# A change to a kernel

A Trainium2 kernel in Tile. Each change is traced through the code before it is run; then its result is given, and at the end why.

## The inputs

From the reference program:

~~~python
D_MODEL = 1024
BATCH = 1
SEQ = 128
DEPTH = 2
DEC_BATCH = 1
DEC_SEQ = 512
PAST_LEN = 256
GRID_W = 64
N_MIXERS = 2
N_NA_LAYERS = (DEPTH + 1) // 2
N_SSM_LAYERS = DEPTH // 2
NA_HEADS = 16
HEAD_DIM = D_MODEL // NA_HEADS
ATTN_SCALE = HEAD_DIM ** -0.5
WIN_R = 8
WIN_C = 16
Q_BLOCK_C = 16
KEY_BLOCK_C = 2 * WIN_C
ATTN_Q_BLOCK = 128
SSM_GROUP = 16
SSM_GROUPS = D_MODEL // SSM_GROUP
SSM_STATE = 64
N_DIR = 2
D_FF = -(-8 * D_MODEL // (3 * 256)) * 256
N_MOD = 6
EPS = 1e-6
kernel_name = "hybrid_natten_s5_diffusion_step"
~~~

The reference program's inputs, by name, type and shape:

~~~text
x_prompt: float32 [1, 128, 1024]
x_sample: float32 [1, 512, 1024]
cache_k: float32 [1, 1, 256, 16, 64]
cache_v: float32 [1, 1, 256, 16, 64]
state_ssm_re: float32 [1, 1, 2, 64, 64]
state_ssm_im: float32 [1, 1, 2, 64, 64]
c: float32 [1, 1024]
c_ctx: float32 [1024]
norm_mix: float32 [2, 1024]
norm_ffn: float32 [2, 1024]
ada_w: float32 [2, 1024, 6144]
ada_b: float32 [2, 6144]
na_w_qkv: float32 [1, 1024, 3072]
na_w_o: float32 [1, 1024, 1024]
na_q_gain: float32 [1, 64]
na_k_gain: float32 [1, 64]
na_rpb: float32 [1, 16, 15, 31]
ssm_lambda_re: float32 [1, 2, 64, 64]
ssm_lambda_im: float32 [1, 2, 64, 64]
ssm_log_step: float32 [1, 2, 64]
ssm_b_re: float32 [1, 2, 64, 64, 16]
ssm_b_im: float32 [1, 2, 64, 64, 16]
ssm_c_re: float32 [1, 2, 64, 16, 64]
ssm_c_im: float32 [1, 2, 64, 16, 64]
ssm_d: float32 [1, 1024]
ssm_w_glu: float32 [1, 1024, 2048]
ffn_w1: float32 [2, 1024, 2816]
ffn_w3: float32 [2, 1024, 2816]
ffn_w2: float32 [2, 2816, 1024]
~~~

## The kernel

This version passes the check below. Parts that the changes do not touch are left out, as marked.

~~~python
import itertools
import math
from contextlib import ExitStack
import numpy as np
import concourse.bass as bass
import concourse.tile as tile
from concourse import mybir
from concourse.masks import make_identity
F32 = mybir.dt.float32
F32R = mybir.dt.float32r
BF16 = mybir.dt.bfloat16
F16 = mybir.dt.float16
I32 = mybir.dt.int32
AF = mybir.ActivationFunctionType
ALU = mybir.AluOpType
AX = mybir.AxisListType
PSUM = bass.MemoryType.PSUM
DRAM = bass.MemoryType.DRAM
P = 128
D = 1024
KT = D // P
NTOK = 640
HALF = 320
NCTX = 128
HEADS = 16
HD = 64
NPAIR = HEADS // 2
PAST = 256
DFF = 2816
FT = DFF // P
EPS = 1e-6
NEG = -1.0e30
GROUPS = 64
GC = 16
TC = 8
GT = P // GC
NST = 64
NCOL = 81
WROW = 82
NPW = 9
LS = 4
LOW = 200
MR = 5 * GC
LC = 16
LL = 64
MAGIC = 12582912.0
INV2PI = 1.0 / (2.0 * math.pi)
PI_A = 6.28125
PI_B = float(np.float32(np.uint32(int(np.float32(2 * math.pi - 6.28125).view(np.uint32)) & 0xFFFFF000).view(np.float32)))
PI_C = float(np.float32(2 * math.pi - PI_A - PI_B))
# ... lines 51 to 53 left out
FF_CHUNKS = (8, 8, 6)
BW = 2 * 648 + 16
NP = 96
SH, SC, GA = 0, 1, 2
KEY0 = (0, 64, 192, 256)
VT = {-1: (0,), 0: (1, 2), 1: (5, 6), 2: (6, 7), 3: (3, 4)}
BTYPE = (0, 1, 1, 2)
JOB = 40
FA, FB = 14, 26
WK = 5
NS = 2
AGE = 8
RATE = 6.1
OSP = (0, 2, 4)
RT = 1
PRE = 28
XO = (1, 3, 4, 5)
BLOCKS, GLU_BLOCKS, TMP = 8, 6, 6
HEAD = tuple((i, n) for n in ("wu", "v", "y", "Y", "x", "X") for i in range(2))
TURNS = (0, 1)
def tail_order(n, tail=4):
    r = [(m, h) for m in range(n - tail) for h in range(2)]
    return r + [(m, h) for h in range(2) for m in range(n - tail, n)]
def head_order(n, head=2):
    return [(m, h) for h in range(2) for m in range(head)] + [(m, h) for m in range(head, n) for h in range(2)]
def psplit(ap):
    v = ap.rearrange("p (t j) -> p t j", j=LC + LL)
    return ((0, v[:, :, 0:LC]), (1, v[:, :, LC:]))
class Kernel:
    def __init__(self, tc, a, o, dbg=None, stop=None):
        self.tc, self.nc, self.a, self.o, self.dbg, self.stop = tc, tc.nc, a, o, dbg or {}, stop
    def load_w(self, src, nk, eng=None):
        nc = self.nc
        raw = self.wraw.tile([P, KT, P], F32, tag="wraw", name="wraw")
        nc.sync.dma_start(raw[:, :nk, :], src)
        pool, tag = self.wsets[self.wi % len(self.wsets)]
        self.wi += 1
        wh = pool.tile([P, KT, P], F32R, tag="wh" + tag, name="wh")
        wl = pool.tile([P, KT, P], F32R, tag="wl" + tag, name="wl")
        nc.scalar.activation(wh[:, :nk, :], raw[:, :nk, :], AF.Copy)
        (eng or nc.vector).tensor_tensor(wl[:, :nk, :], raw[:, :nk, :], wh[:, :nk, :], op=ALU.subtract)
        return wh, wl
    def load_pair(self, src):
        self.ri += 1
        raw = self.wraws[self.ri % len(self.wraws)].tile([P, 2, KT * P], F32, tag="wraw", name="wraw")[:, :, : src.shape[2]]
        self.nc.sync.dma_start(raw, src)
        return raw
    def block(self):
        pool, tag = self.blocks[self.wi % len(self.blocks)]
        self.wi += 1
        return [pool.tile([P, 4 * P], F32R, tag=t + tag, name=t) for t in ("wh", "wl")]
    def split_w(self, src):
        parts = [[], []]
        for c in range(0, src.shape[1], 4 * P):
            n = min(4 * P, src.shape[1] - c)
            w = [t[:, :n] for t in self.block()]
            self.split(*w, src[:, c : c + n])
            for p, t in zip(parts, w):
                p.append(t.rearrange("p (k n) -> p k n", n=P))
        return parts
    def wpool(self, es, name, raw, sets):
        self.wraw = es.enter_context(self.tc.tile_pool(name=name + "r", bufs=raw, side="right", reuse_waits="tile"))
        p = es.enter_context(self.tc.tile_pool(name=name, bufs=1, side="right", reuse_waits="tile"))
        self.wsets = [(p, f"{name}{i}") for i in range(sets)]
        self.wi = 0
    def htiles(self, raw=False):
        tiles = [[self.hp.tile([P, 4 * 648], F32R, tag=tag, name=tag) for _ in range(2)] for tag in ("hh", "hl")]
        parts = [[t[k // 4][:, (k % 4) * 648 : (k % 4) * 648 + NTOK] for k in range(KT)] for t in tiles]
        return (parts, tiles) if raw else parts
    def btiles(self, n):
        parts = []
        for _ in range(2):
            t = [self.bp.tile([P, BW], F32R, tag="b", name="bt") for _ in range((n + 1) // 2)]
            parts.append([t[k // 2][:, (k % 2) * 648 : (k % 2) * 648 + NTOK] for k in range(n)])
        return parts
    def linear(self, ps, w, h, nk, c0, ks=None):
        for k in range(nk) if ks is None else ks:
            for i, (x, y) in enumerate(((0, 0), (0, 1), (1, 0))):
                self.nc.tensor.matmul(
                    ps, w[x][k // 4][:, k % 4, :] if isinstance(w[x], list) else w[x][:, k, :], h[y][k][:, c0 : c0 + HALF],
                    start=(k == 0 and i == 0), stop=(k == nk - 1 and i == 2),
                )
    def bank(self, name):
        self.bi = (self.bi + 1) % len(self.banks)
        pool = self.banks[self.bi]
        return pool.tile([P, HALF], F32, tag="aux" if pool is self.aux else "mm", name=name)
    def rstd(self, out, ms, dim):
        nc = self.nc
        t = self.npool.tile([P, HALF], F32, tag="rs", name="rs", bufs=1)
        nc.scalar.activation(out, ms, AF.Abs_reciprocal_sqrt, bias=self.eps, scale=1.0 / dim)
        nc.scalar.activation(t, out, AF.Square)
        nc.vector.scalar_tensor_tensor(t, ms, dim * EPS, t, op0=ALU.add, op1=ALU.mult)
        nc.vector.tensor_scalar(t, t, -0.5 / dim, 1.5, op0=ALU.mult, op1=ALU.add)
        nc.vector.tensor_tensor(out, t, out, op=ALU.mult)
    def later(self, which, ft, layer=1):
        with self.tc.issue_after(self.mark.ins):
            self.ada(layer, which, (ft,))
    def ada(self, layer, which, fts):
        nc = self.nc
        for ft in fts:
            raw = self.adap.tile([P, D], F32, tag="adaw", name="adaw", **self.adaw)
            nc.sync.dma_start(raw, self.a["ada"][layer, which * KT + ft])
            for cond in range(2):
                junk = self.adap.tile([P, D], BF16, tag="adaj", name="adaj", bufs=1)
                nc.vector.scalar_tensor_tensor(
                    junk, raw, 1.0, self.cs[:, cond, :], op0=ALU.mult, op1=ALU.mult,
                    accum_out=self.macc[:, layer, which, ft, cond : cond + 1],
                )
# ... lines 162 to 170 left out
    def modcol(self, layer, which, ft, cond):
        return self.mod[:, layer, which, ft, cond : cond + 1]
    def sumsq_add(self, half, m):
# ... lines 174 to 178 left out
        s = self.npool.tile([P, HALF], F32, tag="xr", name="sq", bufs=4)
# ... lines 180 to 182 left out
        else:
            ms = self.aux.tile([P, HALF], F32, tag="aux", name="ms")
# ... lines 185 to 188 left out
    def modulate(self, hi, lo, t, x, r, layer, sub, k, segs):
        nc = self.nc
        parts = [[v for _, v in segs(ap)] for ap in (hi, lo, t, x, r)]
        for (c, _), hi, lo, t, x, r in zip(segs(t), *parts):
            scale, shift = self.modcol(layer, 3 * sub + SC, k, c), self.modcol(layer, 3 * sub + SH, k, c)
            nc.vector.scalar_tensor_tensor(t, x, scale, r, op0=ALU.mult, op1=ALU.mult)
            self.turnstile = nc.scalar.activation(hi, t, AF.Identity, bias=shift)
            self.mark = nc.vector.scalar_tensor_tensor(lo, t, shift, hi, op0=ALU.add, op1=ALU.subtract)
    def split(self, hi, lo, x):
        self.nc.scalar.activation(hi, x, AF.Copy)
        self.mark = self.nc.vector.tensor_tensor(lo, x, hi, op=ALU.subtract)
    def residual(self, x, m, c0, ps, gate_which, layer):
        nc = self.nc
        xs = x[:, m, c0 : c0 + HALF]
        for (c, xi), (_, pi) in zip(psplit(xs), psplit(ps)):
            self.mark = nc.vector.scalar_tensor_tensor(
                xi, pi, self.modcol(layer, gate_which, m, c), xi, op0=ALU.mult, op1=ALU.add
            )
    def move(self, dst, src):
        self.nc.sync.dma_start(dst.bitcast(F32), src.bitcast(F32))
    def dump(self, name, ap):
        if name in self.dbg:
            self.nc.sync.dma_start(self.dbg[name], ap)
    def run(self):
        tc, nc, a = self.tc, self.nc, self.a
        with ExitStack() as es:
            pool = lambda name, bufs=1, **kw: es.enter_context(tc.tile_pool(name=name, bufs=bufs, **kw))
# ... lines 216 to 218 left out
            self.ident = cp.tile([P, P], F32, name="ident")
            make_identity(nc, self.ident)
            self.ones = cp.tile([P, P], F32, name="ones")
            nc.gpsimd.memset(self.ones, 1.0)
            self.eps = cp.tile([P, 1], F32, name="eps")
            nc.gpsimd.memset(self.eps, EPS)
            self.halfpi = cp.tile([P, 1], F32, name="halfpi")
            nc.gpsimd.memset(self.halfpi, math.pi / 2)
            x0 = self.xp.tile([P, KT, NTOK], F32, tag="x", name="x0")
            self.cs = cp.tile([P, 2, D], F32, name="cs")
            self.adab = cp.tile([P, 2, 6, KT], F32, name="adab")
            self.normg = cp.tile([P, 2, 2, KT], F32, name="normg")
            self.macc = cp.tile([P, 2, 6, KT, 2], F32, name="macc")
            self.mod = cp.tile([P, 2, 6, KT, 2], F32, name="mod")
            self.lt = cp.tile([P, 7, GROUPS], F32, name="lt")
            self.e16 = cp.tile([P, 2, GROUPS], F32, name="e16")
            self.bi, self.rs = 0, [None, None]
            self.adaw, self.junk = {}, 1
            with ExitStack() as l0:
                right = lambda name, bufs, l=l0: l.enter_context(tc.tile_pool(name=name, bufs=bufs, side="right", reuse_waits="tile"))
                psum = lambda name, bufs: l0.enter_context(tc.tile_pool(name=name, bufs=bufs, space=PSUM))
# ... lines 240 to 259 left out
            with ExitStack() as l1:
                right = lambda name, bufs: l1.enter_context(tc.tile_pool(name=name, bufs=bufs, side="right", reuse_waits="tile"))
                self.wraws, self.ri = [right("w1r", 1)], 0
                psum = lambda name, bufs: l1.enter_context(tc.tile_pool(name=name, bufs=bufs, space=PSUM))
# ... lines 264 to 273 left out
                with ExitStack() as l2:
                    glu = lambda name, bufs: l2.enter_context(tc.tile_pool(name=name, bufs=bufs, side="right", reuse_waits="tile"))
# ... lines 276 to 289 left out
    def attention_layer(self, x0):
        tc, nc, a = self.tc, self.nc, self.a
        with ExitStack() as es:
            pool = lambda name, bufs=1, **kw: es.enter_context(tc.tile_pool(name=name, bufs=bufs, **kw))
# ... lines 294 to 296 left out
            self.gain = self.ap.tile([P, P], F32, name="gain", bufs=1)
            self.gcol = self.ap.tile([P, 2], F32, name="gcol", bufs=1)
            self.mhalf = self.ap.tile([P, 12], F32, name="mhalf", bufs=1)
# ... lines 300 to 307 left out
            ot = self.xp.tile([P, NPAIR, NTOK], F32, tag="x", name="ot")
            fill = itertools.chain(self.projections(len(jobs) - 1), self.out_start(ot))
            ada = iter([(wh, ft) for wh in (GA, 4, 3) for ft in range(KT)])
            units = [(hp, b, j) for hp in range(NPAIR) for b in range(-1, 4) for j in range(2)]
            n = len(units)
            goal = [0]
            for i in range(n):
# ... lines 315 to 317 left out
            with tc.manual_schedule(engines={nc.tensor.engine}):
# ... lines 319 to 326 left out
                for i in range(-4, n + 1):
                    to = (PRE - JOB) * (-1 - i) // 4 if i < 0 else goal[min(i + 1, len(goal) - 1)]
                    if i + 4 < n:
                        st[i + 4] = self.scores(*units[i + 4])
# ... lines 331 to 334 left out
                    if 0 <= i + 2 < n:
                        self.weigh(st[i + 2])
                    if i > 0 and units[i - 1][2]:
                        self.turn(st[i - 1], ot)
                        if i % 10 == 0:
# ... lines 340 to 343 left out
                    if 0 <= i < n:
                        self.values(st[i], st.get(i - 1))
                    if i >= 0 and i % 10 in (3,6,9):
                        w = next(ada, None)
                        if w:
                            self.later(*w, 0)
                for _ in fill:
                    pass
                self.out_split(ot)
            self.x = ot
    def start(self, x0, es):
        nc, a = self.nc, self.a
        ct = self.ap.tile([P, KT, 2], F32, name="condt", bufs=1)
        nc.sync.dma_start(ct, a["cond_t"])
        nc.scalar.activation(ct, ct, AF.Silu)
        rows = [[p.tile([P, 512], F32, tag=tag, name="mods") for _ in range(2)] for p, tag in ((self.psT, "pt"), (self.mm, "mm"))]
        raws = [self.hp.tile([P, 4, 512], F32, tag=("hh", "hl")[k % 2], name="adas") for k in range(KT // 2)]
        self.row_sums(rows[0], ct, 0, [raws[k // 2][:, k % 2 * 2 : k % 2 * 2 + 2, :] for k in range(KT)], range(KT), x0)
        self.ssm_lambda()
        acc = self.ap.tile([P, 2, NTOK], F32, tag="qkh", name="sqsum")[:, 0, :]
        for k in range(KT):
            sq = acc if k == 0 else self.ap.tile([P, 2, NTOK], F32, tag="qkl", name="sq0")[:, 0, :]
# ... lines 366 to 369 left out
        for tag in ("hh", "hl"):
            t = self.hp.tile([P, 2, 1024], F32, tag=tag, name="adas")
# ... lines 372 to 374 left out
        tp = self.psT.tile([P, 512], F32, tag="pt", name="modT")
        self.row_sums(rows[1], ct, 1, slots, range(2))
        ms = [self.psS.tile([P, 512], F32, tag="s", name="ms") for _ in range(2)]
        for i in range(2):
            nc.tensor.matmul(ms[i][:, :HALF], self.ones, acc[:, i * HALF : (i + 1) * HALF], start=True, stop=True)
        rs = self.ap.tile([P, 2, NTOK], F32, tag="qkh", name="rs0")
# ... lines 381 to 394 left out
        h = self.h
        (kind, i), w = self.jw.pop(0)
        self.jqk[0] = [self.ap.tile([P, 2, NTOK], F32R, tag=tag, name=tag) for tag in ("qkh", "qkl")]
        ps = [self.psT.tile([P, 512], F32, tag="pt", name="qkps") for _ in range(2)]
        ps += [self.psS.tile([P, 512], F32, tag="s", name="qkps") for _ in range(3)]
# ... lines 400 to 412 left out
    def row_sums(self, rows, ct, half, raws, ks, x0=None):
        for k in ks:
            if half and k == WK:
                with self.tc.issue_after(self.loaded.ins):
                    self.fetch()
            self.loaded = self.nc.sync.dma_start(raws[k], self.a["ada_first"][k, :, :, half * 512 : (half + 1) * 512])
            if x0 is not None and k == 0:
                self.lam = self.ap.tile([P, 12, GROUPS], F32, name="lam", bufs=1)
                self.nc.sync.dma_start(self.lam[:, 0:3], self.a["ssm_lam"])
                self.nc.sync.dma_start(self.adab, self.a["ada_b"])
                self.nc.sync.dma_start(self.normg, self.a["norms"])
            if x0 is not None and k in XO:
                i = 2 * XO.index(k)
                self.nc.sync.dma_start(x0[:, i : i + 2, :], self.a["x_old"][:, i : i + 2, :])
            for w in (SH, SC):
                self.nc.tensor.matmul(rows[w][:2, :], ct[:, k, :], raws[k][:, w, :], start=(k == 0), stop=(k == KT - 1))
    def row_turn(self, rows, half, tp):
        nc, n = self.nc, KT // 2
        row = self.ap.tile([P, 2, 512], F32, tag="qkl", name="modrow")[:2]
# ... lines 432 to 445 left out
    def fetch(self):
        job = next(self.jobs, None)
        if job is None:
            return
        src = self.a["w_qk" if job[0] == "qk" else "w_v"][job[1]]
        w = [self.load_w(src[i], KT, None if self.jqk else self.nc.gpsimd) for i in range(2)]
        v = lambda ap: ap.rearrange("p a b -> p (a b)").rearrange("p (k n) -> p k n", n=256)
        self.jw.append((job, [[v(w[i][part]) for i in range(2)] for part in range(2)]))
    def token_matmuls(self, ps, t, w, k):
        for i, (x, y) in enumerate(((0, 0), (0, 1), (1, 0))):
            self.nc.tensor.matmul(
                ps, self.h[x][k][:, t * P : (t + 1) * P], w[y][k // 4][:, k % 4, :],
                start=(k == 0 and i == 0), stop=(k == KT - 1 and i == 2),
            )
    def projections(self, n):
        late, piece = [], 0
        for _ in range(n):
            self.fetch()
            (kind, i), w = self.jw.pop(0)
            if kind == "qk":
                self.jqk[i] = [self.ap.tile([P, 2, NTOK], F32R, tag=tag, name=tag) for tag in ("qkh", "qkl")]
# ... lines 467 to 469 left out
            for t0, n in ((0, 2), (2, 2), (4, 1)):
                ps = self.mm.tile([P, 512], F32, tag="mm", name="qkps")
                for t in range(t0, t0 + n):
                    for k in range(KT):
                        self.token_matmuls(ps[:, (t - t0) * 256 : (t - t0 + 1) * 256], t, w, k)
                        yield
                        piece += 1
                        if late and late[0][0] == piece:
                            self.qk_store(*late.pop(0)[1:])
                if kind == "qk":
                    late.append((piece + AGE, self.qk_norm([ps[:, : n * 256]])[0], t0, n, i))
# ... lines 481 to 485 left out
        for _ in range(8):
# ... lines 487 to 489 left out
    def qk_norm(self, parts):
        nc = self.nc
        v = lambda ap: ap.rearrange("p (t d) -> p t d", d=HD)
        ss = self.ap.tile([P, 12], F32, tag="ss", name="ss", bufs=4)
        sums, g = [], 0
        for ps in parts:
            n = ps.shape[1]
            sq = self.ap.tile([P, 512], F32, tag="nn", name="sqn", bufs=1)[:, :n]
# ... lines 498 to 504 left out
        for ps, r in zip(parts, sums):
            n = ps.shape[1]
            if c == 512:
                c = 0
                ys.append(self.ap.tile([P, 512], F32, tag="yn", name="yn", bufs=3))
# ... lines 510 to 512 left out
    def qk_store(self, y, t0, n, hp):
        nc = self.nc
        if t0 == 0:
            kn = self.ap.tile([P, P], F32, tag="kn", name="kn", bufs=1)
            nc.gpsimd.tensor_tensor(kn, y[:, P : 2 * P], self.gain, op=ALU.mult)
            nc.sync.dma_start(self.o["new_k"][:, hp * P : (hp + 1) * P], kn)
        tq = self.psT.tile([P, 512], F32, tag="pt", name="tq")
# ... lines 520 to 527 left out
    def vtile(self):
        return self.ap.tile([P, 3, 10, P], BF16, tag="vp", name="vp", bufs=3)
    def v_parts(self, dst, src):
        nc = self.nc
        rr = self.ap.tile([P, 2, P], F32, tag="rr", name="rr")[:, : src.shape[1], :]
        nc.scalar.activation(dst(0), src, AF.Copy)
        nc.vector.tensor_tensor(rr, src, dst(0), op=ALU.subtract)
        nc.scalar.activation(dst(1), rr, AF.Copy)
        nc.vector.tensor_tensor(dst(2), rr, dst(1), op=ALU.subtract)
    def v_split(self, c, ps, t0, n):
        nc = self.nc
        if t0 == 0:
            y = self.ap.tile([P, 2 * P], F32, tag="rr", name="vnew")
            nc.scalar.activation(y, ps[:, 0].rearrange("p h d -> p (h d)"), AF.Copy)
            nc.sync.dma_start(self.o["new_v"][:, c * 2 * P : (c + 1) * 2 * P], y)
        for pr in range(2):
            vp = self.jv[2 * c + pr]
            self.v_parts(lambda i: vp[:, i, t0 : t0 + n, :], ps[:, :, pr, :])
    def v_rest(self, hp):
        nc, vp = self.nc, self.jv[hp]
        nc.vector.tensor_copy(vp[:HD, :, 5:8, :], vp[HD:, :, 1:4, :])
        nc.vector.tensor_copy(vp[HD:, :, 5:8, :], vp[:HD, :, 2:5, :])
        cv = self.ap.tile([P, 2, P], F32, tag="ck", name="cv", bufs=1)
        nc.sync.dma_start(cv, self.a["cache_v"][hp])
        self.v_parts(lambda i: vp[:, i, 8:10, :], cv)
    def scores(self, hp, b, j):
        nc, a = self.nc, self.a
        if b < 0 and j == 0:
            ck = self.ap.tile([P, PAST], F32, tag="ck", name="ck", bufs=1)
            nc.sync.dma_start(ck, a["cache_k"][hp])
            c = [self.ap.tile([P, PAST], F32R, tag=tag, name=tag) for tag in ("ch", "cl")]
            nc.scalar.activation(c[0], ck, AF.Copy, scale=-1.0)
            nc.vector.scalar_tensor_tensor(c[1], ck, -1.0, c[0], op0=ALU.mult, op1=ALU.subtract)
            bm = [self.ap.tile([P, 3, PAST], F32, tag="bm", name="bm") for _ in range(2)]
# ... lines 562 to 567 left out
        s = self.psS.tile([P, 512], F32, tag="s", name="s")
        p = self.ap.tile([P, 512], F32, tag="p", name="p")
        sm = self.ap.tile([P, 8], F32, tag="sm", name="sm", bufs=4)
# ... lines 571 to 580 left out
        else:
            n = 2 * PAST
            self.mark = nc.vector.tensor_reduce(sm[:, 3:4], s[:, PAST:], axis=AX.X, op=ALU.min)
            nc.vector.tensor_tensor_reduce(
                s[:, :PAST], s[:, :PAST], bm[j][:, BTYPE[b], :], -1.0, sm[:, 3:4], op0=ALU.add, op1=ALU.min, accum_out=sm[:, 0:1]
            )
            nc.scalar.activation(p, s, AF.Exp, bias=sm[:, 0:1], scale=-1.0, accum_out=sm[:, 1:2])
        nc.vector.reciprocal(sm[:, 2:3], sm[:, 1:2])
        return {"hp": hp, "b": b, "j": j, "n": n, "p": p, "sm": sm}
    def weigh(self, u):
        nc, n, p = self.nc, u["n"], u["p"]
        pt = self.psT.tile([P, 512], F32, tag="pt", name="pt")
        for i in range(n // P):
            nc.tensor.transpose(pt[:, i * P : (i + 1) * P], p[:, i * P : (i + 1) * P], self.ident)
        u["w"] = ph, pl = [self.ap.tile([P, 512], F16, tag=tag, name=tag, bufs=3) for tag in ("ph", "pl")]
        nc.scalar.activation(ph[:, :n], pt[:, :n], AF.Copy)
        nc.vector.tensor_tensor(pl[:, :n], pt[:, :n], ph[:, :n], op=ALU.subtract)
    def values(self, u, before):
        nc, j, b, vp = self.nc, u["j"], u["b"], self.jv[u["hp"]]
        if j == 0:
            u["otok"] = self.ap.tile([P, P], F32, tag="otok", name="otok")
# ... lines 602 to 605 left out
        o = self.psT.tile([P, 512], F32, tag="pt", name="po")[:, :HD]
        i = 0
        for t, v in enumerate(vt):
            for x, part in ((ph, 0), (ph, 1), (ph, 2), (pl, 0), (pl, 1)):
                nc.tensor.matmul(
                    o, x[:, t * P : (t + 1) * P], vp[:, part, v, j * HD : (j + 1) * HD],
                    start=(i == 0), stop=(i == 5 * len(vt) - 1),
                )
                i += 1
        nc.scalar.activation(u["otok"][:, j * HD : (j + 1) * HD], o, AF.Copy, scale=u["sm"][:, 2:3])
    def turn(self, u, ot):
        nc, hp, b = self.nc, u["hp"], u["b"]
        pt = self.psT.tile([P, 512], F32, tag="pt", name="turn")[:, :P]
# ... lines 619 to 628 left out
    def out_split(self, ot, n=NPAIR):
        for k in self.turned[:n]:
            if k in OSP:
                self.nc.scalar.activation(self.out[0][k], ot[:, k, :], AF.Copy)
                self.nc.gpsimd.tensor_tensor(self.out[1][k], ot[:, k, :], self.out[0][k], op=ALU.subtract)
            else:
                self.split(self.out[0][k], self.out[1][k], ot[:, k, :])
            self.nc.sync.dma_start(ot[:, k, :], self.a["x_new"][:, k, :])
        self.turned = self.turned[n:]
    def out_start(self, ot):
        self.out = self.htiles()
        self.ow = {0: self.load_w(self.a["w_o"][0], KT)}
        while len(self.turned) < NPAIR - 1:
            yield
        self.out_split(ot, NS)
        self.ops = {}
        for half in range(2):
            self.ops[half] = self.mm.tile([P, HALF], F32, tag="mm", name="mmps")
            for k in range(KT - 1):
                if not half and k + NS < KT - 1:
                    self.out_split(ot, 1)
                self.linear(self.ops[half], self.ow[0], self.out, KT, half * HALF, (k,))
                yield
    def attention_out(self):
        nc, a, o = self.nc, self.a, self.out
        x = self.x
        self.acc = [self.accp.tile([P, HALF], F32, tag="acc", name="acc") for _ in range(2)]
        self.fh = self.btiles(KT)
        w, norm = self.ow, self.ffn_norm()
        for m, half in tail_order(KT):
# ... lines 659 to 670 left out
        for _ in norm:
            pass
        self.dump("x1", x)
    def tail(self, norm, m, half, n=4):
        if half and KT - n <= m < KT - 1:
            for _ in range((KT - 1) * (m + 1 - KT + n) // (n - 1) - (KT - 1) * (m - KT + n) // (n - 1)):
                next(norm, None)
    def ffn_norm(self):
        for half in range(2):
            c = slice(half * HALF, (half + 1) * HALF)
            for k in range(KT):
                t = self.npool.tile([P, HALF], F32, tag="xr", name="xr", bufs=4)
                self.modulate(self.fh[0][k][:, c], self.fh[1][k][:, c], t, self.x[:, k, c], self.rs[half], 0, 1, k, psplit)
                yield
    def ffn(self):
        nc, a, x, h = self.nc, self.a, self.x, self.fh
        self.acc = [self.accp.tile([P, HALF], F32, tag="acc", name="acc") for _ in range(2)]
        todo = [(5, ft, 0) for ft in range(KT)] + [(wh, ft, 1) for wh in (SC, SH, GA) for ft in range(KT)]
        f0 = 0
        for ci, nf in enumerate(FF_CHUNKS):
            last = ci == len(FF_CHUNKS) - 1
            norm = self.ssm_input() if last else iter(())
            g = self.htiles()
            w = {}
            for f, half in head_order(nf, 2 if ci == 0 else 0):
# ... lines 696 to 702 left out
                s = self.npool.tile([P, HALF], F32, tag="xr", name="silu", bufs=4)
# ... lines 704 to 706 left out
                next(self.bg, None)
                if half and todo and f0 + f > 2:
                    self.later(*todo.pop(0))
            w = {}
            for m, half in tail_order(KT, 4 if last else 0):
                if m not in w:
                    w[m] = self.load_w(a["w2_0"][m, :, f0 : f0 + nf, :], nf)
                c0 = half * HALF
                ps = self.bank("p2")
                self.linear(ps, w[m], g, nf, c0)
                self.residual(x, m, c0, ps, 5, 0)
                if last:
                    self.sumsq_add(half, m)
                    self.tail(norm, m, half)
                if half:
                    next(self.bg, None)
                    if todo:
                        self.later(*todo.pop(0))
            f0 += nf
            if ci == 1:
                for _ in self.bg:
# ... lines 728 to 730 left out
                self.tables = self.ssm.enter_context(self.tc.tile_pool(name="tables", bufs=2, reuse_waits="tile"))
                self.tab = {0: self.ssm_tables(0)}
        for _ in norm:
            pass
    def fast_norm(self):
        self.fb = fb = {n: self.fast_tiles(self.bp) for n in ("21", "12", "11", "22")}
        for half in range(2):
            c = slice(half * HALF, (half + 1) * HALF)
            for k in range(KT):
                t = self.npool.tile([P, HALF], F32, tag="xr", name="xr", bufs=4)
                hi, lo = (u[:, k % 4, :] for u in fb[f"{k // 4 + 1}{half + 1}"])
                self.modulate(hi, lo, t, self.x[:, k, c], self.rs[half], 1, 1, k, psplit)
                yield
    def fast_tiles(self, pool):
        return [pool.tile([P, BW], F32R, tag="b", name="fb")[:, : 4 * HALF].rearrange("p (k n) -> p k n", k=4) for _ in range(2)]
    def fast_sum(self, x, y, op):
        e = self.nc.gpsimd if next(self.turns) else self.nc.vector
        t = self.tmp.tile([P, HALF], F32, tag="c", name="sum")
        e.tensor_tensor(t, x, y, op=op)
        return t
    def fast_inputs(self, late):
        fb, add, sub = self.fb, ALU.add, ALU.subtract
        names = ("11+22", "-21-22") if late else ("21-11", "12-22", "11+12")
        fb.update((n, self.fast_tiles(self.bp if late else self.bp2)) for n in names)
        self.turns = itertools.cycle(TURNS)
        for k in range(4):
            part = lambda n: [t[:, k, :] for t in fb[n]]
            whole = lambda n: self.fast_sum(*part(n), add)
            if late:
                t = self.fast_sum(whole("11"), whole("22"), add)
                self.split(*part("11+22"), t)
                d = self.fast_sum(whole("21-11"), t, add)
                hi, lo = part("-21-22")
                self.nc.scalar.activation(hi, d, AF.Copy, scale=-1.0)
                self.nc.vector.scalar_tensor_tensor(lo, d, -1.0, hi, op0=ALU.mult, op1=ALU.subtract)
            else:
                b11 = whole("11")
                self.split(*part("21-11"), self.fast_sum(whole("21"), b11, sub))
                b12 = whole("12")
                self.split(*part("12-22"), self.fast_sum(b12, whole("22"), sub))
                self.split(*part("11+12"), self.fast_sum(b11, b12, add))
    def fast(self, src, done):
        nc, b = self.nc, self.fb
        q = self.load_pair(src).rearrange("p f (h n) -> p (f h) n", h=2)
        ps, tmp = {}, {}
        def product(n, right, x, op=None, y=None):
            w = self.block()
            v = q[:, x]
            if op is not None:
                v = self.tmp.tile([P, 4 * P], F32, tag="s", name="wsum", bufs=2)
                nc.gpsimd.tensor_tensor(v, q[:, x], q[:, y], op=op)
            self.split(*w, v)
            ps[n] = self.bank("f" + n)
            for k in range(4):
                for i, (x, y) in enumerate(((0, 0), (0, 1), (1, 0))):
                    nc.tensor.matmul(ps[n], w[x][:, k * P : (k + 1) * P], b[right][y][:, k, :], start=(k == 0 and i == 0), stop=(k == 3 and i == 2))
        def copy(n):
            tmp[n] = self.tmp.tile([P, HALF], F32, tag="c", name="copy")
            self.turnstile = nc.scalar.activation(tmp[n], ps[n], AF.Copy)
        def sum_up(n, x, y, op, new=True):
            if new:
                tmp[n] = self.tmp.tile([P, HALF], F32, tag="c", name="part")
            nc.vector.tensor_tensor(tmp[n], ps[x], tmp[y], op=op)
        def step(n):
            if n == "w":
                product("w", "11", 2, ALU.add, 3)
                copy("w")
            elif n == "u":
                product("u", "21-11", 3)
                done(1, 0, ps["u"], tmp["w"])
            elif n == "v":
                product("v", "22", 0, ALU.add, 1)
                copy("v")
                sum_up("11", "u", "v", ALU.subtract)
            elif n == "y":
                product("y", "12-22", 0)
                done(0, 1, ps["y"], tmp["v"])
                sum_up("w", "y", "w", ALU.subtract, False)
            elif n == "Y":
                product("z", "11+12", 2, ALU.subtract, 0)
                sum_up("w", "z", "w", ALU.add, False)
            elif n == "x":
                product("x", "11+22", 0, ALU.add, 3)
                done(1, 1, ps["x"], tmp["w"])
                sum_up("11", "x", "11", ALU.add, False)
            else:
                product("z", "-21-22", 3, ALU.subtract, 1)
                done(0, 0, ps["z"], tmp["11"])
        return lambda names: [step(n) for n in names]
    def fast_first(self, g):
        nc, fb = self.nc, self.fb
        raw = [self.load_pair(self.a[f"w{i}_1"][:2].rearrange("f p k n -> p f (k n)")) for i in (1, 3)]
        w = [[self.split_w(r[:, f, :]) for r in raw] for f in range(2)]
        for f, half in head_order(2):
            h = [[t[:, k, :] for n in ("1", "2") for t in (fb[n + str(half + 1)][i],) for k in range(4)] for i in range(2)]
            p1, p3 = self.bank("p1"), self.bank("p3")
            self.linear(p1, w[f][0], h, KT, 0)
            self.linear(p3, w[f][1], h, KT, 0)
            s = self.npool.tile([P, HALF], F32, tag="xr", name="silu", bufs=4)
            self.turnstile = nc.scalar.activation(s, p1, AF.Silu)
            nc.vector.tensor_tensor(s, s, p3, op=ALU.mult)
            self.split(*(v[f][:, half * HALF : (half + 1) * HALF] for v in g), s)
            if half and f == 0:
                self.fast_inputs(False)
        self.fast_inputs(True)
    def fast_ffn(self):
        nc, a, x = self.nc, self.a, self.x
        todo = [(5, ft) for ft in range(KT)]
        f0 = 0
        for ci, nf in enumerate(FF_CHUNKS):
            g = self.htiles()
            if ci == 0:
                self.fast_first(g)
            for f in range(0 if ci else 2, nf, 2):
                s = {}
                def gate(i, j, p, q):
                    s[i, j] = t = self.npool.tile([P, HALF], F32, tag="xr", name="silu", bufs=4)
                    nc.vector.tensor_tensor(t, p, q, op=ALU.add)
                    nc.scalar.activation(t, t, AF.Silu)
                def value(i, j, p, q, f=f, s=s):
                    t = self.tmp.tile([P, HALF], F32, tag="c", name="value")
                    nc.vector.tensor_tensor(t, p, q, op=ALU.add)
                    nc.vector.tensor_tensor(t, t, s[i, j], op=ALU.mult)
                    self.split(*(h[f + i][:, j * HALF : (j + 1) * HALF] for h in g), t)
                unit = [self.fast(a[f"w{w}_1"][f0 + f : f0 + f + 2].rearrange("f p k n -> p f (k n)"), d) for w, d in ((1, gate), (3, value))]
                if ci or f > 2:
                    for _ in range(min(4, len(todo))):
                        self.later(*todo.pop(0))
                for i, names in ((0, "wuvyYxX"), (1, "wuvyYxX")) if ci or f > 2 else HEAD:
                    unit[i](names)
            w = {}
            for m in range(KT):
                if m % 2 == 0:
                    raw = self.load_pair(a["w2_1"][m : m + 2, :, f0 : f0 + nf, :].rearrange("m p k n -> p m (k n)"))
                    w = [self.split_w(raw[:, i, :]) for i in range(2)]
                for half in range(2):
                    c0 = half * HALF
                    ps = self.bank("p2")
                    self.linear(ps, w[m % 2], g, nf, c0)
                    self.residual(x, m, c0, ps, 5, 1)
                    if ci == len(FF_CHUNKS) - 1:
                        nc.sync.dma_start(self.o["y"][:, m, c0 : c0 + HALF], x[:, m, c0 : c0 + HALF])
            f0 += nf
    def cmul(self, e, outr, outi, ar, ai, br, bi, tmp, neg=False):
        e.tensor_tensor(outr, ar, br, op=ALU.mult)
        e.tensor_tensor(tmp, ai, bi, op=ALU.mult)
        e.tensor_tensor(outr, outr, tmp, op=ALU.subtract)
        e.tensor_tensor(outi, ar, bi, op=ALU.mult)
        e.tensor_tensor(tmp, ai, br, op=ALU.mult)
        if neg:
            e.scalar_tensor_tensor(outi, outi, -1.0, tmp, op0=ALU.mult, op1=ALU.subtract)
        else:
            e.tensor_tensor(outi, outi, tmp, op=ALU.add)
    def trig_arg(self, out, th, t):
        e = self.nc.vector
        e.tensor_scalar(t, th, INV2PI, MAGIC, op0=ALU.mult, op1=ALU.add)
        e.tensor_scalar(t, t, -MAGIC, None, op0=ALU.add)
        for i, c in enumerate((PI_A, PI_B, PI_C)):
            e.scalar_tensor_tensor(out, t, -c, out if i else th, op0=ALU.mult, op1=ALU.add)
        e.tensor_scalar(out, out, PI32, -PI32, op0=ALU.min, op1=ALU.max)
    def exp(self, out, x, t, r, i):
        e = self.nc.vector
        e.tensor_scalar(x, x, 88.0, -87.0, op0=ALU.min, op1=ALU.max)
        e.tensor_scalar(t, x, 1.0 / math.log(2.0), MAGIC, op0=ALU.mult, op1=ALU.add)
        e.tensor_scalar(t, t, -MAGIC, None, op0=ALU.add)
# ... lines 896 to 940 left out
    def ssm_prep(self):
        nc, a = self.nc, self.a
        sp, e = self.sp, nc.vector
        G, L = GROUPS, 2 * NST
        are, aim, fre, fim, _, c8, s8 = (self.lt[:, i] for i in range(7))
        qd = self.dp.tile([2 * KT, TC, 2, 4, L], F32, name="qd")
        f4 = self.e16
        ch = sp.tile([P, 5, G], F32, tag="tmp", name="chain")
        t = ch[:, 4]
        v, n = (fre, fim), (ch[:, 0], ch[:, 1])
        for k in range(TC):
            ps = self.aux.tile([P, 512], F32, tag="aux", name="zT")
            for i in range(2):
                nc.tensor.transpose(ps[:G, i * L : (i + 1) * L], v[i], self.ident)
            z = sp.tile([G, 2, L], F32, tag="qb", name="zk")
# ... lines 956 to 967 left out
        pt = sp.tile([P, 2, NPW, G], F32, name="ptab")
        ch = sp.tile([P, 5, G], F32, tag="tmp", name="chain")
# ... lines 970 to 984 left out
        self.bbp = sp.tile([P, 2, GT // 2, 6, GC], F32, name="bbp")
        nc.gpsimd.memset(self.bbp.rearrange("p i g k c -> p (i g k c)"), 0.0)
        dcol = sp.tile([MR, G], F32, name="dcol")
        nc.sync.dma_start(dcol[64:MR], a["ssm_d"])
        yield
        self.bd = self.dp.tile([KT, P, 2, GT, L], F32, name="bd")
        self.cd = self.dp.tile([KT, 2, P, 2, GT // 2, P], F32, name="cd")
        self.md = self.dp.tile([KT, 2, P, GT // 2, P], F32, name="md")
        self.ed = self.dp.tile([KT, P, 2, GT, NCOL], F32, name="ed")
# ... lines 994 to 1004 left out
    def rotations(self, g0, c8, s8):
        nc, sp = self.nc, self.sp
        et = sp.tile([P, 2, GT, LL + 1 + NCOL], F32, tag="A", name="etab")
# ... lines 1008 to 1014 left out
        while n < LL:
            tmp = sp.tile([P, GT, 32], F32, tag="etmp", name="etmp")[:, :, :n]
# ... lines 1017 to 1021 left out
    def store_rotations(self, ct, et):
        nc = self.nc
        g0 = ct * GT
        en, ex = et[:, :, :, : LL + 1], et[:, :, :, LL + 1 :]
        e = nc.gpsimd
        for i in range(2):
            e.tensor_copy(ex[:NST, i, :, 0 : LC + 1], en[:NST, i, :, 1 : LC + 2])
            e.tensor_copy(ex[:NST, i, :, LC + 1 :], en[:NST, i, :, 1:])
            e.tensor_copy(ex[NST:, i, :, 0 : LC + 1], en[NST:, i, :, LC::-1])
            e.tensor_copy(ex[NST:, i, :, LC + 1 :], en[NST:, i, :, LL:0:-1])
            e.tensor_copy(self.e16[:, i, g0 : g0 + GT], en[:, i, :, LC])
        e.dma_start(self.ed[ct].rearrange("p i g c -> p (i g) c"), ex.rearrange("p i g c -> p (i g) c"))
    def input_matrices(self, ct, h, qd):
        nc, a, sp = self.nc, self.a, self.sp
        n = 8 * NST
        qb = sp.tile([P, 2, 2, n], F32, tag="qb", name="qb")
        nc.sync.dma_start(qb[:, 0].rearrange("p i x -> p (i x)"), qd[2 * ct + h].rearrange("t i g l -> t (i g l)").unsqueeze(1).broadcast_to([TC, GC, 2 * n]))
        nc.sync.dma_start(qb[:, 1].rearrange("p i x -> p (i x)"), a["ssm_bc"][2 * ct + h].unsqueeze(0).broadcast_to([TC, GC, 2 * n]))
        o = sp.tile([P, 2, n], F32, tag="o", name="bout")
        tmp = sp.tile([P, n], F32, tag="tmp", name="btmp")
        self.cmul(nc.vector, o[:, 0, :], o[:, 1, :], qb[:, 0, 0, :], qb[:, 0, 1, :], qb[:, 1, 0, :], qb[:, 1, 1, :], tmp)
        nc.sync.dma_start(self.bd[ct, :, :, 4 * h : 4 * h + 4, :].rearrange("p i g l -> p i (g l)"), o)
    def chunk_outputs(self, ct, h, pt, fe):
# ... lines 1045 to 1047 left out
        cb = sp.tile([P, 2, 2, n, GC], F32, tag="cb", name="cb")
        nc.sync.dma_start(cb.rearrange("p a i g c -> p (a i g c)"), a["ssm_cb"][2 * ct + h])
        co = sp.tile([P, 2, n, NPW, GC], F32, tag="co", name="co")
        tmp = sp.tile([P, n, NPW, GC], F32, tag="tmp", name="ctmp")
# ... lines 1052 to 1062 left out
        tmp = sp.tile(s4, F32, tag="tmp", name="bbt")
# ... lines 1064 to 1069 left out
        lg = sp.tile([P, 2, n, LS, GC], F32, tag="o", name="lg")
# ... lines 1071 to 1075 left out
    def chunk_response(self, ct, h, c, dcol):
# ... lines 1077 to 1080 left out
        dm = sp.tile([MR, n, GC], F32, tag="dm", name="dm")
# ... lines 1082 to 1085 left out
        td = self.dp.tile([GC, n, (2 * TC - 1) * GC], F32, tag="td", name="td", bufs=2)
        kk = sp.tile([MR, n, LS * GC], F32, tag="tmp", name="kk")
        ps = self.aux.tile([P, 512], F32, tag="aux", name="kkps")
# ... lines 1089 to 1106 left out
    def ssm_input(self):
        nc, x = self.nc, self.x
        self.ut = [[self.bp.tile([P, BW], F32, tag="b", name=name) for _ in range(KT // 2)] for name in ("u", "uu")]
# ... lines 1110 to 1113 left out
        for half in range(2):
            for k in range(KT):
                t = self.npool.tile([P, HALF], F32, tag="xr", name="xr", bufs=4)
# ... lines 1117 to 1124 left out
                if k % 2:
                    for t in range(4 * half, 4 * half + 4):
                        dst = self.ut[1][k // 2][t * GC : (t + 1) * GC, : 2 * 648].rearrange("p (g n) -> p g n", g=GT)
                        e = nc.gpsimd if half and t % 2 else nc.sync
                        e.dma_start(dst, u[k // 2][:, t].rearrange("p k j -> p (k j)"))
                yield
    def ssm_tables(self, ct):
        nc = self.nc
        bt = self.tables.tile([P, 2, GT, 2 * NST], F32, tag="bt", name="bt")
        nc.sync.dma_start(bt, self.bd[ct])
        et = self.tables.tile([P, 2, GT * NCOL], F32, tag="et", name="et")
        nc.sync.dma_start(et, self.ed[ct].rearrange("p i g c -> p i (g c)"))
        cm = [(self.mp if ct % 2 else self.tables).tile([P, 2, GT // 2, P], F32, tag="cm", name="cm", bufs=2) for _ in range(2)]
        for h in range(2):
            nc.sync.dma_start(cm[h], self.cd[ct, h])
        return bt, et, cm
    def ssm_layer(self):
        tc, nc, a = self.tc, self.nc, self.a
        NW = GT * WROW
        NX = GT * NCOL
        uu = lambda g, ct: self.ut[1][ct // 2][:, (g * 2 + ct % 2) * NCOL : (g * 2 + ct % 2) * NCOL + NP]
        u = self.u
        with self.ssm as es:
            pool = lambda name, bufs=1, **kw: es.enter_context(tc.tile_pool(name=name, bufs=bufs, **kw))
# ... lines 1149 to 1154 left out
            s0 = rp.tile([P, 2, GROUPS], F32, name="s0")
            nc.sync.dma_start(s0, a["ssm_s0"])
            fin = self.lt[:, 0:2]
            dmask = rp.tile([P, WROW], F32, name="dmask")
# ... lines 1159 to 1161 left out
            w = [rp.tile([P, NW + 1], F32, name=f"w{i}") for i in range(2)]
            xb = rp.tile([P, 4 * NX + 16], F32, name="xb")
            nc.gpsimd.memset(xb, 0.0)
            dc = rp.tile([P, NW + 1], F32, name="dec")
# ... lines 1166 to 1169 left out
            def states(ct):
                tab = self.tab.pop(ct) if ct in self.tab else self.ssm_tables(ct)
                mt = [mp.tile([P, GT // 2, P], F32, tag="mt", name="mt", bufs=3) for _ in range(2)]
                for h in range(2):
                    self.loaded = nc.sync.dma_start(mt[h], self.md[ct, h])
                ps = []
                for i in range(2):
                    s = psa.tile([P, 2, 512], F32, tag=f"s{i}", name="sps")
                    for g in range(GT):
                        nc.tensor.matmul(s[:, g // 4, (g % 4) * NP : (g % 4 + 1) * NP], tab[0][:, i, g], uu(g, ct), start=True, stop=True)
                    ps.append(s[:, :, : 4 * NP].rearrange("p b (g c) -> p b g c", c=NP)[:, :, :, :NCOL])
                return ps, *tab[1:], mt
            ahead, lower = states(0), []
            for ct in range(KT):
# ... lines 1184 to 1193 left out
                for i in range(2):
                    t2 = mp.tile([P, NX], F32, tag="t2", name="t2", bufs=2)
# ... lines 1196 to 1198 left out
                if lower:
                    with tc.issue_after(last.ins):
                        lower.pop()()
                if ct < KT - 1:
                    ahead = states(ct + 1)
# ... lines 1204 to 1207 left out
                for i in range(2):
                    nc.scalar.activation(w[i][:NST, LC + 1 : NW : WROW], s0[:NST, i, g0 : g0 + GT], AF.Copy)
                    nc.scalar.activation(w[i][NST:, WROW : NW + 1 : WROW], s0[NST:, i, g0 : g0 + GT], AF.Copy)
                    v = mp.tile([P, NW + 1], F32, tag=f"v{i}", name="v")
# ... lines 1212 to 1216 left out
                for i in range(2):
                    xp = xb[:, xt[i] : xt[i] + NX], mp.tile([P, NX], F32, tag="t2", name="t2", bufs=2)
                    for j, e in enumerate((cs, sn)):
                        nc.vector.scalar_tensor_tensor(g3(xp[j]), vs[i ^ j], -1.0 if i or j else 1.0, g3(e), op0=ALU.mult, op1=ALU.mult)
                    (nc.vector if i else nc.gpsimd).tensor_tensor(xp[0], xp[0], xp[1], op=ALU.add)
                y = psa.tile([P, 2, 512], F32, tag="y", name="y")
# ... lines 1223 to 1228 left out
                if ct % 2 == 0:
                    zg = mp.tile([P, GT, 2, LC + LL], F32, tag="zg", name="zg")
# ... lines 1231 to 1250 left out
            fo = mp.tile([P, 2, GROUPS], F32, tag="t2", name="fo", bufs=2)
            ft = mp.tile([P, GROUPS], F32, tag="t2", name="ft", bufs=2)
# ... lines 1253 to 1255 left out
            self.acc = [self.accp.tile([P, HALF], F32, tag="acc", name="acc") for _ in range(2)]
            self.early = {0: [self.mm.tile([P, HALF], F32, tag="mm", name=n) for n in ("pg", "pv")]}
            self.glu_early(0)
    def load_b(self, src):
        nc = self.nc
        r = []
        for raw in (v[:, i, :].rearrange("p (k n) -> p k n", n=P) for v in (self.load_pair(src),) for i in range(2)):
            w = [self.bp.tile([P, BW], F32R, tag="b", name="bw")[:, : KT * P].rearrange("p (k n) -> p k n", n=P) for _ in range(2)]
            nc.scalar.activation(w[0], raw, AF.Copy)
            nc.gpsimd.tensor_tensor(w[1], raw, w[0], op=ALU.subtract)
            r.append(w)
        return r
    def glu_pair(self, m):
        return self.a["w_glu"].rearrange("(i m) p k n -> m p i (k n)", i=2)[m]
    def glu_early(self, half):
        for i in range(2):
            self.linear(self.early[half][i], self.gw[0][1 - i], self.z, KT, half * HALF, range(KT - 2))
    def glu(self):
# ... lines 1274 to 1277 left out
        for m, half in tail_order(KT, 3):
# ... lines 1279 to 1286 left out
            s = self.npool.tile([P, HALF], F32, tag="xr", name="sig", bufs=4)
# ... lines 1288 to 1296 left out
def perm_features():
    p = np.arange(D).reshape(KT, GT, GC)
    return np.ascontiguousarray(p.transpose(0, 2, 1)).reshape(-1)
def perm_layer0():
    s = np.arange(512).reshape(8, 8, 8).transpose(1, 0, 2).reshape(-1)
    return np.concatenate([np.arange(128), 128 + s])
def perm_layer1():
    p = np.arange(128).reshape(LC, TC)
    s = 128 + np.arange(512).reshape(LL, TC)
    return np.concatenate([p, s], 0).T.reshape(-1)
def bias_index():
    idx = np.full((3, 2, 8, 8, 4, 8, 8), 15 * 31, np.int64)
    for kind, blk in enumerate((0, 1, 3)):
        col0 = min(max(blk * 16 - 8, 0), 32)
        g2, r, c, kg, kr, kc = np.meshgrid(*[np.arange(n) for n in (2, 8, 8, 4, 8, 8)], indexing="ij")
        qcol = blk * 16 + g2 * 8 + c
        kcol = col0 + kg * 8 + kc
        rel = kcol - np.clip(qcol - 8, 0, 48)
        ok = (rel >= 0) & (rel < 16)
        dc = np.clip(kcol - qcol, -15, 15)
        idx[kind] = np.where(ok, (kr - r + 7) * 31 + dc + 15, 15 * 31)
    return idx.reshape(3, 128, 256).transpose(1, 0, 2)
def wtiles(w, n_in, n_out):
    return np.ascontiguousarray(w.reshape(n_in, P, n_out, P).transpose(2, 1, 0, 3))
def layout(i):
# ... lines 1322 to 1334 left out
    r["qkgain"] = np.stack([np.tile(i["na_q_gain"][0], 2), np.tile(i["na_k_gain"][0], 2)], 1)
    r["kgain"] = np.tile(i["na_k_gain"][0], 2)[None]
# ... lines 1337 to 1363 left out
OUTS = {
# ... lines 1365 to 1370 left out
def kernel(**inputs):
# ... lines 1372 to 1375 left out
    for name, v in layout({k: np.asarray(v) for k, v in inputs.items()}).items():
        arrays[f"in_{name}"] = v
        ins[name] = nc.dram_tensor(f"in_{name}", v.shape, mybir.dt.from_np(v.dtype), kind="ExternalInput").ap()
    for name, shape in OUTS.items():
        outs[name] = nc.dram_tensor(f"out_{name}", shape, F32, kind="ExternalOutput").ap()
# ... lines 1381 to 1392 left out
~~~

## The check

Each version is built for the chip and then run in the instruction-level simulator with its race detector on. The run must end, and the outputs must be finite and agree with the reference within bounds. A version can fail by a data race, a semaphore race, a deadlock, NaN or inf, wrong values, a read of memory that it has not written, or a refusal by the build. The simulator fills memory that was never written with NaN and refuses most reads of bytes that still belong to an earlier tile. Tile gives a tile its slot at its first write; tiles of one tag take their slots in the order in which the code first writes them, while other ready work may be reordered; a deadlock over slots is found when the kernel is built.

## Change 1, to the kernel above

~~~diff
--- before.py
+++ after.py
@@ -71,6 +71,7 @@
 BLOCKS, GLU_BLOCKS, TMP = 8, 6, 6
 HEAD = tuple((i, n) for n in ("wu", "v", "y", "Y", "x", "X") for i in range(2))
 TURNS = (0, 1)
+FULL, AT = 4, 0
 def tail_order(n, tail=4):
     r = [(m, h) for m in range(n - tail) for h in range(2)]
     return r + [(m, h) for h in range(2) for m in range(n - tail, n)]
@@ -819,9 +820,11 @@
         return lambda names: [step(n) for n in names]
     def fast_first(self, g):
         nc, fb = self.nc, self.fb
-        raw = [self.load_pair(self.a[f"w{i}_1"][:2].rearrange("f p k n -> p f (k n)")) for i in (1, 3)]
-        w = [[self.split_w(r[:, f, :]) for r in raw] for f in range(2)]
-        for f, half in head_order(2):
+        w = []
+        for f, half in ((p + f, half) for p in range(0, FULL, 2) for f, half in head_order(2)):
+            if f == len(w):
+                raw = [self.load_pair(self.a[f"w{i}_1"][f : f + 2].rearrange("f p k n -> p f (k n)")) for i in (1, 3)]
+                w += [[self.split_w(r[:, i, :]) for r in raw] for i in range(2)]
             h = [[t[:, k, :] for n in ("1", "2") for t in (fb[n + str(half + 1)][i],) for k in range(4)] for i in range(2)]
             p1, p3 = self.bank("p1"), self.bank("p3")
             self.linear(p1, w[f][0], h, KT, 0)
@@ -830,7 +833,7 @@
             self.turnstile = nc.scalar.activation(s, p1, AF.Silu)
             nc.vector.tensor_tensor(s, s, p3, op=ALU.mult)
             self.split(*(v[f][:, half * HALF : (half + 1) * HALF] for v in g), s)
-            if half and f == 0:
+            if half and f == AT:
                 self.fast_inputs(False)
         self.fast_inputs(True)
     def fast_ffn(self):
@@ -841,7 +844,7 @@
             g = self.htiles()
             if ci == 0:
                 self.fast_first(g)
-            for f in range(0 if ci else 2, nf, 2):
+            for f in range(0 if ci else FULL, nf, 2):
                 s = {}
                 def gate(i, j, p, q):
                     s[i, j] = t = self.npool.tile([P, HALF], F32, tag="xr", name="silu", bufs=4)
@@ -853,10 +856,10 @@
                     nc.vector.tensor_tensor(t, t, s[i, j], op=ALU.mult)
                     self.split(*(h[f + i][:, j * HALF : (j + 1) * HALF] for h in g), t)
                 unit = [self.fast(a[f"w{w}_1"][f0 + f : f0 + f + 2].rearrange("f p k n -> p f (k n)"), d) for w, d in ((1, gate), (3, value))]
-                if ci or f > 2:
+                if ci or f > FULL:
                     for _ in range(min(4, len(todo))):
                         self.later(*todo.pop(0))
-                for i, names in ((0, "wuvyYxX"), (1, "wuvyYxX")) if ci or f > 2 else HEAD:
+                for i, names in ((0, "wuvyYxX"), (1, "wuvyYxX")) if ci or f > FULL else HEAD:
                     unit[i](names)
             w = {}
             for m in range(KT):
~~~

### Trace

1. The diff, hunk by hunk.
- Hunk 1 adds module constants `FULL, AT = 4, 0`. No buffer is touched.
- Hunk 2 makes `fast_first` walk f over 0..3 instead of 0..1. It loads weights lazily with `if f == len(w)`, through `load_pair` (tag `wraw`) and `split_w` (`wh`/`wl` block tags). PSUM banks come from `self.bank`, and `g` columns `v[f]` are written for f up to 3.
- Hunk 3 gates `fast_inputs(False)` with `f == AT`, which is `f == 0`.
- Hunk 4 starts the chunk 0 Strassen-like loop at `FULL` instead of 2.
- Hunk 5 moves two tests from `f > 2` to `f > FULL`. One guards the pops from `todo`, the other selects `HEAD`.

2. Order of the generator. `head_order(2)` has head=2, so it gives (0,0),(1,0),(0,1),(1,1). With p = 0 and 2 the trips are (0,0),(1,0),(0,1),(1,1),(2,0),(3,0),(2,1),(3,1). At (0,0) `len(w)` is 0, so the first load runs and `len(w)` becomes 2. At (1,0) the test is 1 == 2, with no load. At (2,0) it is 2 == 2, so `[2:4]` is loaded and `len(w)` becomes 4. At (3,1) the test is 3 == 4. Thus `w[f]` always exists, and `r[:, i, :]` with i in 0..1 matches the two features in the slice. The inner `p` and `f` of the generator are its own, so nothing outside is shadowed.

3. Can the second set of weights overwrite blocks still needed? Each `split_w` covers KT*P = 1024 columns in pieces of 512, so it takes two blocks. Two features times two matrices times two is 8 blocks, which equals `BLOCKS = 8` if `self.blocks` is built from that constant (the setup is left out). The second group takes those slots again. The readers of `w[0]` and `w[1]` are the linears of (0,0) to (1,1), all written before (2,0), and no later line indexes `w[0]` or `w[1]`. The new `wh` writes therefore wait on earlier matmuls, for the slots they reuse. Those matmuls need banks drained by earlier work, also written before. No cycle appears.

4. Raw tiles: the pair for w1 and w3 is requested together, as `raw = [... for i in (1, 3)]`. At (2,0) the previous pair has had its last read in the splits at (0,0). Two raws are live at once, the same number as on the first load, so the demand on `wraw` does not grow.

5. Does the source tile set `fb` live long enough? The h list reads `fb["11"]`, `["21"]`, `["12"]`, `["22"]` up to trip (3,1). `fast_inputs(False)` at (0,1) allocates from `bp2` under its own names "21-11", "12-22", "11+12" and updates `fb` without replacing the plain names. `fast_inputs(True)`, which allocates from `bp`, still stands after the loop. All reads of "12" precede it, so a slot it takes from "12" has no later reader.

6. Indices of `g`: `htiles` yields KT = 8 columns per part. f = 0..3 from `fast_first` and f = 4, 5, 6, 7 from the loop `range(4, 8, 2)` fill all eight that `self.linear(ps, w[m % 2], g, nf, c0)` reads with nf = 8. Every column has one writer.

7. `HEAD` at f = 4: `ci or f > FULL` is `0 or 4 > 4`, false, so `HEAD` runs there once. Its sequence per unit is wu, v, y, Y, x, X, each product after what it consumes. The late operands "11+22" and "-21-22" are written by `fast_inputs(True)` before. This closes.

8. The other test on the same condition governs `for _ in range(min(4, len(todo))): self.later(*todo.pop(0))`. What does `todo` supply? It is `[(5, ft) for ft in range(KT)]`, eight entries, each calling `later(5, ft)` with the default `layer=1`, hence `self.ada(1, 5, (ft,))`. That makes the gate column of layer 1, which = 5, feature tile ft.

9. Count of pops in chunk 0, before the change: f runs 2, 4, 6. At f = 2 there are none; at f = 4 four (ft 0..3); at f = 6 four (ft 4..7). All eight are traced before the second loop of chunk 0.
After the change: f runs 4, 6. At f = 4, `4 > 4` is false, so none. At f = 6, four pops give ft 0, 1, 2, 3. The loop ends with (5,4), (5,5), (5,6), (5,7) still in `todo`.

10. Who reads these columns, and when? Still in chunk 0, `for m in range(KT)` runs `self.residual(x, m, c0, ps, 5, 1)`. That uses `self.modcol(layer, gate_which, m, c)`, which is `self.mod[:, 1, 5, m, c : c + 1]`, as the per-partition scalar of `scalar_tensor_tensor`. For m = 0..3 the column was traced at f = 6. For m = 4 the read is of `mod[:, 1, 5, 4, 0:1]`, whose `later` call comes only in chunk 1 at f = 0, where `ci` is 1 and four more are popped.

11. Can the scheduler make the order right anyway? Tile derives dependencies from the order in which the code is written. The read in chunk 0 is traced before the write in chunk 1, so the pair becomes a write-after-read: the write is held behind the read, which rules out rescue by reordering.

12. Is the column written elsewhere? The visible callers of `later` and `ada` cover, for layer 0, GA, 4, 3 and 5, and for layer 1 SC, SH and GA in `ffn`. `start` makes SH and SC of the first layer. The only visible maker of (1, 5) is `todo` in `fast_ffn`. Parts of `run` and the tail of `ada` are left out; no printed line initialises `mod` after `self.mod = cp.tile(...)`. On the printed lines, ft 4..7 of (1,5) hold never-written bytes at that read, which the simulator keeps as NaN.

13. Consequence: in chunk 0, m = 4, half 0, the residual multiplies the PSUM partial sums by an unwritten scalar and adds it into `x[:, 4, ...]`. The later chunks add to the same x, so the damage reaches output `y`.

14. Forecast. The load order, blocks, banks, `fb` lifetimes and `g` columns hold. The moved threshold halves the gate work done before chunk 0's residuals, and the missing four gate columns are read before any write on every schedule. The first failure should be the read of unwritten `mod` columns at m = 4; NaN in x follows from it, and finite wrong values would need an initialisation that no printed line shows.

Verdict before the run: it reads memory that it has not written, or goes out of bounds (chance of passing: 4 in 100).

### Result

The version read memory that it had not written, or went out of bounds.

~~~text
RuntimeError: Attempt to read data for sbuf tensor mod_82 (id: 15) accessed memory that's uninitialized
~~~

## Trying a fix

Steps 9 and 10 found this: the tensor `mod_82` in the message is `self.mod`, whose gate columns for layer 1, which 5, ft 4 to 7 are still in `todo` when chunk 0's `self.residual(x, m, c0, ps, 5, 1)` runs. All eight pops must precede it, so f = 4 has to pop four too.

~~~diff
--- before.py
+++ after.py
@@ -857,5 +857,5 @@
                     self.split(*(h[f + i][:, j * HALF : (j + 1) * HALF] for h in g), t)
                 unit = [self.fast(a[f"w{w}_1"][f0 + f : f0 + f + 2].rearrange("f p k n -> p f (k n)"), d) for w, d in ((1, gate), (3, value))]
-                if ci or f > FULL:
+                if ci or f >= FULL:
                     for _ in range(min(4, len(todo))):
                         self.later(*todo.pop(0))
~~~

With `f >= FULL`, chunk 0 pops ft 0 to 3 at f = 4 and ft 4 to 7 at f = 6, as before the change, so every gate column is traced before the residuals. `HEAD` still runs once, at f = 4. New is that the first four `later` calls follow `fast_inputs(True)` directly, behind its last mark; slots should recycle in order. A second fault in the left-out pool sizes or block setup could have been hidden, but the load order looks sound. Chance of passing: 88 in 100.

The patched version passed the check.

The run confirms that four pops at f = 4 cure the fault; it was not run on a chip. It does not bear out "has to pop four too": `min(8, len(todo))` at f = 6 would also trace all eight. Nor "All eight pops must precede it": the residual at m reads only the gate column of ft = m. Given up are four pops deferred from f = 4; `HEAD` stays put.

## Why change 1 failed

The deciding rule, from the code, is that a gate column must be traced before the residual that reads it. Before the change the loop over f = 2, 4, 6 with the test `f > 2` protected these lines: 4 + 4 pops. By the code a chip would be harmed too: it would scale the partial sums by whatever bytes lay there. Not run on a chip.

The trace in hindsight. The forecast was right. Steps 8 to 10 decided it; recounted, they hold, and the patched version passed.

Step 3 used `BLOCKS = 8` for a pool set up in left-out lines, and step 4 did not check the setup of `self.wraws`; both were conditional or harmless. Step 12 could not see the left-out part of `run`; the message settles that doubt, since an unwritten read of `mod` shows that nothing had initialised the bytes that were read. The NaN in x that step 14 foresaw was not seen, because the read itself was refused. The run of the patched version showed no second fault.

To carry over. When a loop's start is moved later and work is popped from a list under a threshold in that loop, recount the pops that remain and compare them with every item the code after the loop reads.
